# Transformer trunk with two recurrent mixers, an MLP and gated embedding

A Trainium2 kernel in Tile, and a series of changes to it. Each change is traced through the code, then its result is given.

The kernel runs 2048 tokens in four quarters of 512 through two recurrent mixers, an output projection, an MLP whose products use a Strassen scheme, and a gated per-layer embedding. Matmul operands are split into a rounded high part and a remainder, and three TensorE products per operand pair sum in a PSUM bank. Side work is written as Python generators that an `agenda` resumes at `tick()` and `half()` calls placed between matmuls, so tick numbers fix the order in which the code is traced. Weights pass through the `raw` (2 slots) and `whl` (3 slots) tags of `wp`, and results that outlive a phase go through DRAM tiles such as `mixd` and `yod`. Tile orders accesses by their dependencies and grants each tag's slots in the order of first writes.

## The inputs

The reference program's inputs, by name, type and shape:

~~~text
x: float32 [1, 2048, 1024]
p: float32 [1, 1, 2048, 256]
pre_mix_norm: float32 [1, 1024]
w_in: float32 [1, 1024, 4104]
gdn_conv: float32 [1, 4, 1536]
gdn_a_log: float32 [1, 4]
gdn_dt_bias: float32 [1, 4]
gdn_norm: float32 [1, 128]
hgrn_lb_logits: float32 [1, 512]
hgrn_norm: float32 [1, 128]
w_out: float32 [1, 1024, 1024]
post_mix_norm: float32 [1, 1024]
pre_mlp_norm: float32 [1, 1024]
w_mlp_up: float32 [1, 1024, 4096]
w_mlp_down: float32 [1, 4096, 1024]
post_mlp_norm: float32 [1, 1024]
w_ple_proj: float32 [1, 256, 1024]
ple_norm: float32 [1, 1024]
w_ple_gate: float32 [1, 1024, 1024]
~~~

## The kernel

This version passes the check below. Parts that the changes do not touch are left out, as marked.

~~~python
from contextlib import ExitStack
from functools import partial
import numpy as np
import concourse.bass as bass
import concourse.tile as tile
from concourse import mybir
from concourse._compat import with_exitstack
F32 = mybir.dt.float32
F32R = mybir.dt.float32r
BF16 = mybir.dt.bfloat16
U32 = mybir.dt.uint32
AF = mybir.ActivationFunctionType
ALU = mybir.AluOpType
AX = mybir.AxisListType
PSUM = bass.MemoryType.PSUM
DRAM = bass.MemoryType.DRAM
P = 128
T = 2048
D = 1024
KD = D // P
QT = 512
NQ = T // QT
NC = QT // P
FF = 4096
PLE = 256
EPS = 1e-6
LEVELS = (1, 2, 4, 8, 16, 32, 64)
SB = 32
NB = P // SB
GR = P // (NC * NB)
GC = SB // GR
R_PREMIX, R_POSTMIX, R_PREMLP, R_POSTMLP, R_PLE = 0, 8, 16, 24, 32
R_GNORM, R_HNORM, R_LB, R_CONV = 40, 41, 42, 46
N_ROWS = R_CONV + 48
C_IDENT, C_NEG, C_UNIT, C_MASK = 0, 1, 3, 4
N_CONST = C_MASK + len(LEVELS)
OUT_ORDER = ("00 01 02 03 04 05 06 07 17 16 15 12 13 14 10 11 20 21 30 22 31 23 32 24 33 34 25 26 27 35 36 37")
SHARE = 6
TOGETHER = ((1, 7), (1, 6))
OUT_STEPS = (1, 5) + tuple(range(7, 20)) + (20, 26)
OUT_LAST = (1, 4) + tuple(range(5, 18)) + (19, 23)
MLP_STEPS = (1, 5) + tuple(range(7, 25, 2))
AMID_STEPS = (1, 5) + tuple(range(12, 39, 3))
A_STEPS = ((3, 6, 7, 8, 9, 10, 12, 14) + tuple(range(16, 24)) + (24, 26, 28, 30, 32, 34, 36)
           + tuple(o for c in range(38, 54, 4) for o in (c, c + 1.5, c + 2.5))
           + (53, 55, 57, 59, 60, 61, 63, 64))
I_STEPS = (22,)
B_STEPS = (24, 26, 28, 30, 32, 34, 36, 38, 40, 42, 44, 45, 46, 48, 50, 52, 53, 54, 56, 57)
A_AHEAD = (-8, -6)
A_FIRST = (3, 7, 8, 8, 9, 10, 12, 14) + tuple(range(16, 24)) + (24, 26, 29, 32, 34, 36, 37)
A_LAST = (A_STEPS[:16] + (24, 25, 27, 28, 29, 30, 31) + tuple(range(32, 44))
          + (44, 46, 48, 49, 50, 51, 53, 54))
B_LAST = tuple(range(24, 34)) + (35, 36, 37, 39, 41, 42, 43, 44, 46, 47)
LAST = 44
EMBED_STEPS = (tuple(range(2, 14, 2)) + tuple(range(20, 32, 2)) + tuple(range(36, 48, 2)) + tuple(range(52, 60, 2))
               + tuple(range(66, 78)))
def constants():
    j = np.arange(P)[:, None]
# ... lines 59 to 72 left out
def trunk(ctx, tc, x, xT, pT, vecs, w_in, w_ab, gdn_a_log, gdn_dt_bias, w_out, w_up, w_down,
          w_ple, w_gate, consts, out):
    nc = tc.nc
    V, S, G, PE = nc.vector, nc.scalar, nc.gpsimd, nc.tensor
    cp = ctx.enter_context(tc.tile_pool(name="cp", bufs=1))
    ra = ctx.enter_context(tc.tile_pool(name="ra", bufs=10))
    wctx = ctx.enter_context(ExitStack())
    wp = wctx.enter_context(tc.tile_pool(name="wp", bufs=3, side="right"))
    st = ctx.enter_context(tc.tile_pool(name="st", bufs=2))
    sm = ctx.enter_context(tc.tile_pool(name="sm", bufs=3))
    dr = ctx.enter_context(tc.tile_pool(name="dr", bufs=1, space=DRAM))
    pm = ctx.enter_context(tc.tile_pool(name="pm", bufs=2, space=PSUM))
    pp = ctx.enter_context(tc.tile_pool(name="pp", bufs=4, space=PSUM))
    ph = pp
    po = ctx.enter_context(tc.tile_pool(name="po", bufs=2, space=PSUM))
    def bank(name, pool=None):
        return (pool or pm).tile([P, QT], F32, tag="ps", name=name)
    def blk(c):
        return slice(c * P, (c + 1) * P)
    mixers = ctx.enter_context(ExitStack())
    cm = mixers.enter_context(tc.tile_pool(name="cm", bufs=1))
    cst = cm.tile([P, N_CONST, P], F32, name="cst")
    rows = cp.tile([N_ROWS, P], F32, name="rows")
    dec = cp.tile([4, 2], F32, name="dec")
# ... lines 97 to 100 left out
    cols = cp.tile([P, N_ROWS], F32, name="cols")
    ple_w = cp.tile([P, KD], F32, name="ple_w")
    def col(r):
        return cols[:, r : r + 1]
    lg = cols[:, R_LB : R_LB + 4]
    bounds = cp.tile([P, 5, 4], F32, name="bounds")
    lb, lb1, ha, hna, hb = (bounds[:, i] for i in range(5))
    nexpa = cp.tile([4, 1], F32, name="nexpa")
# ... lines 109 to 123 left out
    mhalf = cp.tile([P, NC], F32, name="mhalf")
    V.memset(mhalf, -0.5)
    one = cm.tile([P, P], F32, name="one")
    ones = cp.tile([P, P], F32R, name="ones")
    V.memset(one, 1.0)
    V.tensor_copy(ones, one)
    def rsqrt(v):
        G.tensor_tensor(v, v, mhalf, ALU.pow)
    def split(t, eng, raw):
        S.activation(t[:, 0], raw, AF.Copy)
        eng.tensor_tensor(t[:, 1], raw, t[:, 0], ALU.subtract)
    def weights(name, src, k=KD):
        w = wp.tile([P, 2, k, P], F32R, tag="whl", name=f"w_{name}")
        raw = wp.tile([P, k, P], F32, tag="raw", name=f"raw_{name}", bufs=2)
        nc.sync.dma_start(raw, src)
        split(w, G, raw)
        return w
    cached, sumd = {}, {}
    def keep(key, w):
        c = dr.tile([P, 2 * KD * P], F32, name=f"cache_{key}")
        nc.sync.dma_start(c, w.bitcast(F32).rearrange("p h k n -> p (h k n)"))
        cached[key] = c
    def reload(key, name):
        w = wp.tile([P, 2, KD, P], F32R, tag="whl", name=f"w_{name}")
        nc.sync.dma_start(w.bitcast(F32).rearrange("p h k n -> p (h k n)"), cached[key])
        return w
    def gemm(ps, terms):
        n = len(terms)
        for i, (a, b) in enumerate(terms):
            PE.matmul(ps, a, b, start=i == 0, stop=i == n - 1)
    def project(ps, w, xt):
        terms = []
        for k, xk in enumerate(xt):
            terms += [(w[:, 0, k, :], xk[:, 0, :]), (w[:, 0, k, :], xk[:, 1, :]), (w[:, 1, k, :], xk[:, 0, :])]
        gemm(ps, terms)
    def operand(pool, src, name, scale=None, rsb=None, raw=None, stage=None):
        if raw is None:
            raw = stage.tile([P, QT], F32, tag="ld", name=f"raw_{name}", bufs=2)
# ... lines 162 to 164 left out
        t = pool.tile([P, 2, QT], F32R, tag="ring", name=name)
        split(t, V, raw)
        return t
    def plain(t):
        return t[:, 1].bitcast(F32)
    def split_in_place(t):
        S.activation(t[:, 0], plain(t), AF.Copy)
        V.tensor_tensor(t[:, 1], plain(t), t[:, 0], ALU.subtract)
    pair, turns = [False], [0]
    def squares(acc, src, k, name, eng=V):
        if acc is None:
            acc = st.tile([P, QT], F32, tag="acc", name=f"acc_{name}", bufs=3)
            S.activation(acc, src, AF.Square)
        else:
            turns[0] += 1
            if pair[0] and turns[0] % 2:
                sq = st.tile([P, QT], F32, tag="late", name=f"sq_{name}_{k}")
            else:
                sq = st.tile([P, QT], F32, tag="sq", name=f"sq_{name}_{k}", bufs=1)
            S.activation(sq, src, AF.Square)
            eng.tensor_tensor(acc, acc, sq, ALU.add)
        return acc
    def spread(m, name):
        rd = dr.tile([1, QT], F32, name=f"rd_{name}")
        nc.sync.dma_start(rd.rearrange("o (p n) -> (o p) n", n=NC), m)
        return rd
    def spread_load(rd, name, pool=None, tag="rsb", bufs=2):
        rsb = (pool or st).tile([P, QT], F32, tag=tag, name=f"rsb_{name}", bufs=bufs)
        nc.sync.dma_start(rsb, rd.broadcast_to([P, QT]))
        return rsb
    def row_norm(acc, scale, eps, name):
        out = []
        for _ in norm_steps(acc, scale, eps, name, out.append):
            pass
        return out[0]
    def tok(q):
        return slice(q * QT, (q + 1) * QT)
    mixd = [[dr.tile([P, QT], F32, name=f"mixd{q}_{k}") for k in range(KD)] for q in range(NQ)]
    h1d = [[dr.tile([P, QT], F32, name=f"h1d{q}_{k}") for k in range(KD)] for q in range(NQ)]
    h2d = [[dr.tile([P, QT], F32, name=f"h2d{q}_{k}") for k in range(KD)] for q in range(NQ)]
    ed = [[dr.tile([P, QT], F32, name=f"ed{q}_{k}") for k in range(KD)] for q in range(NQ)]
    yod = {q: [dr.tile([P, QT], F32, name=f"yod{q}_{d}") for d in range(KD)] for q in (0, 2, 3)}
    ple_r = [None] * NQ
    def norm_steps(acc, scale, eps, name, done, pool=None):
        hl = st.tile([P, 2, QT], F32R, tag="hl", name=f"hl_{name}", bufs=1)
# ... lines 210 to 216 left out
        sd = dr.tile([1, QT], F32, name=f"sd_{name}")
        nc.sync.dma_start(sd, row)
        yield
        m = sm.tile([P, NC], F32, tag="m", name=f"m_{name}")
# ... lines 221 to 225 left out
        rd = dr.tile([1, QT], F32, name=f"rd_{name}")
        nc.sync.dma_start(rd.rearrange("o (p n) -> (o p) n", n=NC), m)
        done(rd)
    def stage_ple(i, name):
        raw = wp.tile([P, KD, P], F32, tag="raw", name=f"raw_{name}", bufs=2)
        nc.sync.dma_start(raw.rearrange("p (d k) n -> p d k n", k=2),
                          w_ple[4 * i : 4 * i + 4].rearrange("d p k n -> p d k n"))
        def ready(eng):
            w = wp.tile([P, 2, KD, P], F32R, tag="whl", name=f"w_{name}")
# ... lines 235 to 239 left out
    def embed_tile(q, d, w, pt, accs, pool, bufs):
        ps = bank(f"mme_{q}_{d}")
        project(ps, w[:, :, 2 * (d % 4) : 2 * (d % 4) + 2], pt)
        e = pool.tile([P, QT], F32, tag="ld", name=f"e{q}_{d}", bufs=bufs)
# ... lines 244 to 248 left out
    turn, second = [0], []
    def next_pool():
        turn[0] += 1
        return ra if (turn[0] - 1) % 28 < 10 else second[0]
    xin = {}
    def mix_operands(q):
        xin[q] = []
        for k in range(KD):
            t = next_pool().tile([P, 2, QT], F32R, tag="ring", name=f"mixT{q}_{k}")
            nc.sync.dma_start(plain(t), mixd[q][k])
            split_in_place(t)
            xin[q].append(t)
            yield
    order = [(int(s[0]), int(s[1])) for s in OUT_ORDER.split()]
    load_of, last_use, tile_of = [], [], []
    for j, (q, d) in enumerate(order):
        recent = [n for n in range(len(tile_of)) if tile_of[n] == d and n in load_of[-SHARE:]]
        if not recent:
            recent = [len(tile_of)]
# ... lines 268 to 270 left out
        last_use[recent[0]] = j
    staged_out, ready = {}, {}
    def ready_at(n):
        return 0 if n < 3 else sorted(last_use[:n])[n - 3] + 1
    def stage_at(n):
        return 0 if n < 4 else ready_at(n - 2) + 1
    def stage_out(n):
        staged_out[n] = wp.tile([P, KD, P], F32, tag="raw", name=f"raw_out{n}", bufs=2)
        nc.sync.dma_start(staged_out[n], w_out[tile_of[n]])
    def ready_out(n):
        ready[n] = wp.tile([P, 2, KD, P], F32R, tag="whl", name=f"w_out{n}")
        split(ready[n], V, staged_out.pop(n))
    clock, agenda = [0], {}
    def tick():
        for gen in agenda.pop(clock[0], ()):
            next(gen, None)
        clock[0] += 1
    def half():
        for gen in agenda.pop(clock[0] - 0.5, ()):
            next(gen, None)
    with ExitStack() as ectx:
        es = ectx.enter_context(tc.tile_pool(name="es", bufs=1))
        with tc.manual_schedule(engines={mybir.EngineType.SP, mybir.EngineType.Activation, mybir.EngineType.DVE}):
            ple0 = stage_ple(0, "plea0")
            praw = [es.tile([P, 2, QT], F32, name=f"praw{q}") for q in range(2)]
            nc.sync.dma_start(praw[0], pT[:, tok(0)].rearrange("(k p) t -> p k t", p=P))
            rows4 = x[tok(0), :].rearrange("(p c) d -> p c d", c=NC)
            xs = es.tile([P, NC, D], F32, name="xs")
# ... lines 299 to 306 left out
            xraw = es.tile([P, KD, QT], F32, name="xraw")
            def load_xraw(ks):
                for k in ks:
                    nc.sync.dma_start(xraw[:, k : k + 2],
                                      xT[k * P : (k + 2) * P, tok(0)].rearrange("(k p) t -> p k t", p=P))
# ... lines 312 to 314 left out
            ss = sm.tile([P, NC], F32, tag="ss", name="ss_x0")
# ... lines 316 to 335 left out
            def scale_x(k):
                if k < KD:
                    V.scalar_tensor_tensor(xraw[:, k], xraw[:, k], col(R_PREMIX + k), rsb, ALU.mult, ALU.mult)
            def put_x():
                k = len(xts[0])
                xts[0].append(operand(ra, None, f"xt0_{k}", raw=xraw[:, k]))
# ... lines 342 to 353 left out
    with mixers as mctx:
        mp = mctx.enter_context(tc.tile_pool(name="mp", bufs=1))
        m2 = mctx.enter_context(tc.tile_pool(name="m2", bufs=2))
        def flat(t):
            return t.rearrange("p a b -> p (a b)")
        def mt(name, tag, bufs=1, shape=(P, NC, P)):
            return mp.tile(list(shape), F32, tag=tag, name=name, bufs=bufs)
        hist = mp.tile([P, 12, 3], F32, name="hist")
        bound = mp.tile([P, 12, 3], F32, name="bound")
        V.memset(bound, 0.0)
        um = {lev: mp.tile([P, NC // 2, P], F32, name=f"um{lev}") for lev in (5, 6)}
        part = {lev: mp.tile([P, NC // 2, P], F32, name=f"part{lev}") for lev in (5, 6)}
        xt_full = mp.tile([P, NC, P], F32, name="xt_full")
# ... lines 367 to 369 left out
        for h in range(8):
            s0 = mp.tile([P, P], F32, tag=f"S{h}", name=f"S{h}_0", bufs=2)
            G.memset(s0, 0.0)
            state[h] = s0
        def x_scale(q):
            ss2 = sm.tile([P, 2, NC], F32, tag="ss2", name=f"ss2_x{q}")
            rows4 = x[tok(q), :].rearrange("(p c) d -> p c d", c=NC)
            halves, loaded = [(c, a) for c in range(NC) for a in range(2)], []
            for i in range(len(halves) + 1):
                if i < len(halves):
                    c, a = halves[i]
                    t = m2.tile([P, QT], F32, tag="ld", name=f"xs{q}_{c}_{a}", bufs=2)
# ... lines 382 to 388 left out
            ss = sm.tile([P, NC], F32, tag="ss", name=f"ss_x{q}")
# ... lines 390 to 394 left out
        def stage(name, src, k=KD):
            raw = wp.tile([P, k, P], F32, tag="raw", name=f"raw_{name}", bufs=2)
            nc.sync.dma_start(raw, src)
            def ready():
                w = wp.tile([P, 2, k, P], F32R, tag="whl", name=f"w_{name}")
                split(w, V, raw)
                return w
            return ready
        def decays(ps, q):
            gb = mt(f"gb_{q}", "gb", 1, (36, QT))
            sp = m2.tile([4, QT], F32, tag="tmp", name=f"sp_{q}")
            se = m2.tile([4, QT], F32, tag="th", name=f"se_{q}")
# ... lines 407 to 417 left out
            gd = dr.tile([4, QT], F32, name=f"gd{q}")
# ... lines 419 to 429 left out
            gcol = sm.tile([P, NC, 36], F32, tag="gcol", name=f"gcol_{q}", bufs=2)
# ... lines 431 to 433 left out
        def boundary():
            w = cols[:, R_CONV : R_CONV + 36].rearrange("p (t j) -> p t j", t=3)
            V.tensor_tensor(bound, hist, w[:, 0, :, None].broadcast_to([P, 12, 3]), ALU.mult)
            for tap, n in ((1, 2), (2, 1)):
                t = sm.tile([P, 12, n], F32, tag="bt", name=f"bt{tap}", bufs=1)
                V.tensor_tensor(t, hist[:, :, tap:], w[:, tap, :, None].broadcast_to([P, 12, n]), ALU.mult)
                V.tensor_tensor(bound[:, :, :n], bound[:, :, :n], t, ALU.add)
        def conv_silu(ps, j, name, tag, bufs, back):
            acc = m2.tile([P, QT], F32, tag="tmp", name=f"acc_{name}")
# ... lines 443 to 448 left out
            y = m2.tile([P, QT], F32, tag=tag, name=f"y_{name}", bufs=bufs)
# ... lines 450 to 457 left out
        def by_pair(t):
            return t.rearrange("p (n two) i -> p n two i", two=2)
        def odd_back(t):
            return t.rearrange("p (n two b i) -> p n two b i", two=2, b=NB, i=SB)[:, :, 1, ::-1]
        def odd(t):
            return t.rearrange("p (n two b i) -> p n two b i", two=2, b=NB, i=SB)[:, :, 1]
        def even(t):
            return t.rearrange("p (n two i) -> p n two i", two=2, i=P)[:, :, 0]
        def turned(src, name, pool=None):
            ps = bank(f"t_{name}", pool)
            for c in range(NC):
                PE.transpose(ps[:, blk(c)], src[:, blk(c)], ident)
            return ps
        def gate(ps, name):
            zt = m2.tile([P, QT], F32, tag="zt", name=f"zt_{name}", bufs=4)
            S.activation(zt, ps, AF.Silu)
            return zt
        def finish(q, h, pso, zt, extra, eps, n):
            og = st.tile([P, QT], F32, tag="late", name=f"og_{n}")
            sq = st.tile([P, QT], F32, tag="acc", name=f"osq_{n}", bufs=3)
# ... lines 478 to 490 left out
        def rows_of(g):
            return slice(g * SB, (g + 1) * SB)
        def gdn_mixer(q, h, live):
# ... lines 494 to 500 left out
            cd = sm.tile([P, NC], F32, tag="cd", name=f"cd_{n}")
            tail = sm.tile([P, NC], F32, tag="tail", name=f"tail_{n}")
# ... lines 503 to 513 left out
            ssk = sm.tile([P, NC], F32, tag="ssk", name=f"ssk_{n}")
            rk = sm.tile([P, NC], F32, tag="rk", name=f"rk_{n}")
            both_cc = sm.tile([P, 2, NC], F32, tag="cc", name=f"cc_{n}")
            cc, ncc = both_cc[:, 0], both_cc[:, 1]
            inv = sm.tile([P, NC], F32, tag="inv", name=f"inv_{n}")
            psk = turned(kT, f"k{n}", pp)
            ktail = mt(f"kt_{n}", "ktail", 2)
            for c in range(NC):
                junk = m2.tile([P, P], BF16, tag="jk", name=f"jk_{n}_{c}")
# ... lines 523 to 536 left out
            q2 = m2.tile([P, QT], F32, tag="q2", name=f"q2_{n}")
# ... lines 538 to 560 left out
            ud = dr.tile([NC, NB, SB, SB], F32, name=f"ud_{n}")
# ... lines 562 to 590 left out
            xd = dr.tile([NC, NB, SB, SB], F32, name=f"xd_{n}")
# ... lines 592 to 601 left out
            def pairs(out, lhsT, rhs):
                for p in range(2):
                    PE.matmul(out[:, p], lhsT[:, p], rhs[:, p], start=True, stop=True)
            def two(t):
                return t.rearrange("p (n two) i -> p n (two i)", two=2)
            def pair_bank(name):
                return bank(f"{name}_{n}", pp)[:, : QT // 2].rearrange("p (a i) -> p a i", a=2)
# ... lines 609 to 637 left out
            for c in range(NC):
# ... lines 639 to 641 left out
                r = m2.tile([P, P], F32, tag="r", name=f"r_{n}_{c}", bufs=1)
# ... lines 643 to 646 left out
                w = m2.tile([P, P], F32, tag="w", name=f"w_{n}_{c}")
# ... lines 648 to 651 left out
                s2 = mp.tile([P, P], F32, tag=f"S{h}", name=f"S_{n}_{c}", bufs=2)
# ... lines 653 to 658 left out
        def side(t, n, s, late):
            h = n // 2
            return bass.AP(t.tensor, t.offset + (s if late else 0),
                           [list(t.ap[0]), [h - s if late else h + s, 2], [2 * s, h // (2 * s)], [1, s]])
        def side_of_chunks(t, s, late):
            return bass.AP(t.tensor, t.offset + (s if late else 0),
                           [list(t.ap[0]), [QT // 2 - s if late else QT // 2 + s, 2], [P, 2], [2 * s, P // (2 * s)], [1, s]])
        def fold(dst, src, func, scale=1.0):
            for odd in range(2):
                t = src.rearrange("p (n two t) -> p n two t", two=2, t=P)[:, :, odd]
                S.activation(dst[:, odd * QT // 2 : (odd + 1) * QT // 2].rearrange("p (n t) -> p n t", t=P),
                             t[:, :, ::-1] if odd else t, func, scale=scale)
        def hgrn_mixer(q, h, live):
# ... lines 672 to 680 left out
            def by_half(t, s):
                return t.rearrange("p (a n s) -> p a n s", a=2, s=s)
# ... lines 683 to 691 left out
            for lev, s in enumerate(LEVELS):
# ... lines 693 to 718 left out
                if 2 * s < P:
                    keys = m2.tile([P, QT // 2], F32, tag="keys", name=f"keys_{n}_{lev}")
# ... lines 721 to 735 left out
            s3 = mp.tile([P, NC - 1, P], F32, tag="Sx", name=f"Sx_{n}")
            s = [state[4 + h]] + [s3[:, c] for c in range(NC - 1)]
            s.append(mp.tile([P, P], F32, tag=f"S{4 + h}", name=f"S_{n}", bufs=2))
# ... lines 739 to 755 left out
        def to_k(ps, q, h, g, b):
            g["k"] = conv_silu(ps, 4 + h, f"kg{q}_{h}", "kT", 2, True)
        def to_q(ps, q, h, g, b):
            g["q"] = conv_silu(ps, h, f"qg{q}_{h}", "qT", 2, False)
        def to_v(ps, q, h, g, b):
            g["v"] = conv_silu(ps, 8 + h, f"vg{q}_{h}", "vT", 1, True)
        def to_z(ps, q, h, g, b):
            g["z"] = gate(ps, f"zg{q}_{h}")
        def to_f(ps, q, h, g, b):
            n = f"h{q}_{h}"
            th = m2.tile([P, QT], F32, tag="th", name=f"th_{n}")
            fold(th, ps, AF.Tanh, 0.5)
            f = m2.tile([P, QT], F32, tag="f", name=f"f_{n}", bufs=1)
            qk = m2.tile([P, 2, QT], F32, tag="qk", name=f"qk_{n}")
# ... lines 770 to 772 left out
        def to_i(ps, q, h, g, b):
            iT = m2.tile([P, QT], F32, tag="tmp", name=f"iT_h{q}_{h}")
            fold(iT, ps, AF.Copy)
            b["i"] = iT
        def turn_i(q, h, b):
            n = f"h{q}_{h}"
            v = m2.tile([P, NC, P], F32, tag="v", name=f"v_{n}", bufs=2)
            S.activation(flat(v), turned(b.pop("i"), f"i{n}", ph), AF.Copy)
            b["v"] = v
            yield
        def to_hq(ps, q, h, g, b):
            fold(b["qk"][:, 0], ps, AF.Silu)
        def to_hg(ps, q, h, g, b):
            b["z"] = gate(ps, f"gh{q}_{h}")
        KINDS = ((4, to_k), (0, to_q), (8, to_v), (12, to_z), (16, to_f), (20, to_i), (24, to_hq), (28, to_hg))
        decay = {}
        works = []
        def at(t, gen, offsets):
            for o in offsets:
                agenda.setdefault(t + o, []).append(gen)
        def call(t, fn):
            def once():
                fn()
                yield
            at(t, once(), (0,))
        STEPS = SPT = 3
        for q in range(NQ):
            works.append((f"ab{q}", "ab", w_ab, q, None, None, None, None))
            for h in range(4):
                g, b = {}, {}
                t = SPT * len(works)
                for j, then in KINDS:
                    works.append((f"{j}_{q}_{h}", f"in{j + h}", w_in[j + h], q, h, then, g, b))
                a_steps, b_steps = (A_LAST, B_LAST) if (q, h) == (NQ - 1, 3) else (A_STEPS, B_STEPS)
                if h:
                    a_steps = A_AHEAD + a_steps[2:]
                elif q == 0:
                    a_steps = A_FIRST + a_steps[len(A_FIRST) :]
                at(t, gdn_mixer(q, h, g), a_steps)
                at(t, turn_i(q, h, b), I_STEPS)
                at(t, hgrn_mixer(q, h, b), b_steps)
        last, end = t + LAST, SPT * len(works)
        at(end, mix_operands(0), (-14, -11, -3, -3, -2, -2, -1, -1))
        for n, o in enumerate((-12, -8, -4, 0, 4)):
            call(end + o, partial(stage_out, n))
        for n, o in enumerate((-6, -1, 3)):
            call(end + o, partial(ready_out, n))
        finished, held_y, square_sums = [], [], {q: None for q in range(NQ)}
        def early_outs():
            for j, (q, d) in enumerate(order):
                for n in range(3, len(tile_of)):
                    if ready_at(n) == j:
                        ready_out(n)
                for n in range(5, len(tile_of)):
                    if stage_at(n) == j:
                        stage_out(n)
                ps, w = bank(f"mmo_{q}_{d}"), ready[load_of[j]]
                for i in range(3 * KD):
                    k, term = i // 3, i % 3
                    PE.matmul(ps, w[:, term // 2, k, :], xin[q][k][:, term % 2, :], start=i == 0, stop=i == 3 * KD - 1)
                    if i % 4 == 3 and i + 1 < 3 * KD:
                        yield
                        while i > KD and held_y:
                            nc.sync.dma_start(*held_y.pop())
                y = m2.tile([P, QT], F32, tag="ld", name=f"yo{q}_{d}", bufs=2)
                S.activation(y, ps, AF.Copy)
                square_sums[q] = squares(square_sums[q], ps, d, f"o{q}")
                finished.append(j)
                held_y.append((yod[q][d], y))
                yield
        staged, split_w = {}, {}
        def stage_work(j):
            if j < len(works) and works[j][3] == 0:
                staged[j] = stage(works[j][0], works[j][2])
        def split_work(j):
            if j < len(works):
                split_w[j] = staged.pop(j)() if j in staged else reload(works[j][1], works[j][0])
        def keep_work(j):
            if works[j][3] == 0:
                keep(works[j][1], split_w[j])
        def load_x(q):
            rsb = spread_load(x_r[q], f"x{q}", m2, "rsx", 1)
            raws = {}
            def load(k):
                raws[k] = m2.tile([P, QT], F32, tag="ld", name=f"raw_xt{q}_{k}", bufs=2)
                nc.sync.dma_start(raws[k], xT[blk(k), tok(q)])
            def scale(k):
                V.scalar_tensor_tensor(raws[k], raws[k], col(R_PREMIX + k), rsb, ALU.mult, ALU.mult)
            def ready(k):
                t = ra.tile([P, 2, QT], F32R, tag="ring", name=f"xt{q}_{k}")
                split(t, V, raws.pop(k))
                xts[q].append(t)
# ... lines 865 to 868 left out
            for k in (2, 4):
                t = wp.tile([P, 2, QT], F32, tag="raw", name=f"raw_xt{q}_{k}", bufs=2)
# ... lines 871 to 885 left out
        def down_sums(g):
            a = [wp.tile([P, 2, QT], F32, tag="raw", name=f"wd{g}_{i}", bufs=2) for i in range(2)]
# ... lines 888 to 897 left out
            for i, names in enumerate((("2", "3"), ("4", "1"))):
                c = dr.tile([P, 2 * QT], F32, name=f"sumd{g}_{i}")
# ... lines 900 to 913 left out
        with tc.manual_schedule(engines={mybir.EngineType.SP}):
# ... lines 915 to 919 left out
            for j, (name, key, src, q, h, then, g, b) in enumerate(works):
# ... lines 921 to 925 left out
                terms = []
                for k, xk in enumerate(xt):
                    terms += [(w[:, 0, k, :], xk[:, 0, :]), (w[:, 0, k, :], xk[:, 1, :]), (w[:, 1, k, :], xk[:, 0, :])]
                nt = len(terms)
                for s in range(SPT):
                    for i in range(s * nt // SPT, (s + 1) * nt // SPT):
                        if i == (2 * s + 1) * nt // (2 * SPT):
                            half()
                        PE.matmul(ps, *terms[i], start=i == 0, stop=i == nt - 1)
                    if s == SPT - 1 and h is None:
                        at(clock[0], decays(ps, q), (0, 2, 3, 5) if q else (0, 2, 4, 7))
                    tick()
                    if s == SPT - 1 and h is not None:
                        then(ps, q, h, g, b)
            outs = early_outs()
            while clock[0] <= last or len(finished) * SPT < clock[0] - end:
                next(outs)
                half()
# ... lines 944 to 946 left out
            nc.sync.dma_start(*held_y.pop())
    ctx.enter_context(tc.tile_pool(name="pad", bufs=1)).tile([P, 48], F32, name="pad")
    second.append(ctx.enter_context(tc.tile_pool(name="rb", bufs=18, reuse_waits="tile")))
    f2 = ctx.enter_context(tc.tile_pool(name="f2", bufs=1, reuse_waits="tile"))
    octx = ctx.enter_context(ExitStack())
    tp = octx.enter_context(tc.tile_pool(name="tp", bufs=2, reuse_waits="tile"))
    beat = [0]
    def later(gen, offsets):
        for o in offsets:
            agenda.setdefault(clock[0] + o, []).append(gen)
    def mm(ps, a, b, start, stop):
        if beat[0] % 8 == 0:
            tick()
        beat[0] += 1
        PE.matmul(ps, a, b, start=start, stop=stop)
    def product(ps, w, xt, start=True, stop=True):
# ... lines 963 to 965 left out
        n = len(terms)
        for i, (a, b) in enumerate(terms):
            mm(ps, a, b, start and i == 0, stop and i == n - 1)
    def columns(*tiles):
        return [(t[:, 0, k, :], t[:, 1, k, :]) for t in tiles for k in range(t.shape[2])]
    def ytile(name):
        return f2.tile([P, QT], F32, tag="y", name=name, bufs=16)
    def late(src, name):
        t = st.tile([P, QT], F32, tag="late", name=name)
        nc.sync.dma_start(t, src)
        return t
    h1_r = [None] * NQ
    def rstd_steps(acc, scale, eps, name, done, pool=None, home=None, wait=False):
        hl = st.tile([P, 2, QT], F32R, tag="hl", name=f"hl_{name}", bufs=1)
        split(hl, V, acc)
        yield
        ps = bank(f"nrm_{name}", pool or pp)
        PE.matmul(ps, ones, hl[:, 0, :], start=True, stop=False)
        PE.matmul(ps, ones, hl[:, 1, :], start=False, stop=True)
        r = home() if home else st.tile([P, QT], F32, tag="rsb", name=f"r_{name}", bufs=2)
        t = st.tile([P, QT], F32, tag="sq", name=f"rr_{name}", bufs=1)
        V.tensor_scalar(acc, ps, scale, eps, ALU.mult, ALU.add)
        S.activation(r, acc, AF.Ln)
        S.activation(r, r, AF.Exp, scale=-0.5)
        S.activation(t, r, AF.Square)
        V.tensor_tensor(t, t, acc, ALU.mult)
        V.tensor_scalar(t, t, -0.5, 1.5, ALU.mult, ALU.add)
        V.tensor_tensor(r, r, t, ALU.mult)
        if wait:
            yield
        done(r)
    def row_of(rows, q):
        def store(r):
            rows[q] = dr.tile([1, QT], F32, name=f"row{len(kept_rows)}")
            kept_rows.append(rows[q])
            nc.sync.dma_start(rows[q], r[0:1, :])
        return store
# ... lines 1003 to 1034 left out
    def normed(q, ys, acc, skip, gain, dst, name, sums=None, pool=None):
# ... lines 1036 to 1041 left out
        if sums is not None:
            yield from rstd_steps(total, 1.0 / D, EPS, f"{sums}{q}", partial(h1_r.__setitem__, q), pool,
                                  lambda: tp.tile([P, QT], F32, tag="rsn", name=f"rn{q}"))
# ... lines 1045 to 1047 left out
        def y_of(d):
            y = ytile(f"yp{q}_{d}")
            nc.sync.dma_start(y, yod[q][d])
            return y
        total = yield from residual(q, y_of, rsb, lambda d: xT[blk(d), tok(q)], R_POSTMIX, h1d[q], "p", "h")
        yield from rstd_steps(total, 1.0 / D, EPS, f"h{q}", row_of(h1_r, q), po, wait=True)
    def run(gen):
        for _ in gen:
            pass
    tops = {}
    def moving(half, n, k, raw):
        x = next_pool().tile([P, 2, QT], F32R, tag="ring", name=f"t{n}_{half}_{k}")
        split(x, V, raw)
        tops[half][n].append(x)
    def start_operands(half):
        tops[half] = {n: [] for n in ("11", "3", "1", "2", "21", "4", "22")}
    first_b = {}
    def early_operands():
        start_operands(0)
        for k in range(KD // 2):
            for n, kk in (("11", k), ("21", k + KD // 2)):
                b = first_b[kk] = ytile(f"be_{kk}")
                nc.sync.dma_start(b, h1d[0][kk])
                V.scalar_tensor_tensor(b, b, col(R_PREMLP + kk), h1_r[0], ALU.mult, ALU.mult)
                moving(0, n, k, b)
                yield
    def rest_operands(rsb):
        held = []
        for k in range(KD // 2):
            b11, b21 = first_b[k], first_b[k + KD // 2]
            b12, b22 = ytile(f"b2_0_{k}"), ytile(f"b3_0_{k}")
            for b, kk in ((b12, k), (b22, k + KD // 2)):
                nc.sync.dma_start(b, h1d[1][kk])
                V.scalar_tensor_tensor(b, b, col(R_PREMLP + kk), rsb, ALU.mult, ALU.mult)
            yield
            t3 = ytile(f"b4_0_{k}")
            V.tensor_tensor(t3, b22, b12, ALU.subtract)
            V.tensor_tensor(b12, b12, b11, ALU.subtract)
            moving(0, "3", k, t3)
            yield
            t2, t4 = ytile(f"b5_0_{k}"), ytile(f"b6_0_{k}")
            V.tensor_tensor(t2, b22, b12, ALU.subtract)
            V.tensor_tensor(t4, b21, t2, ALU.subtract)
            moving(0, "4", k, t4)
            held.append((t2, b12, b22))
            yield
        for k, raws in enumerate(held):
            for n, raw in zip(("2", "1", "22"), raws):
                moving(0, n, k, raw)
                yield
# ... lines 1098 to 1124 left out
        def get():
            if not kept:
                kept.append(make())
            return kept[0]
        return get
    prep, x = None, {}
    def u_block(n, t, raw):
        x[n] = t
        split(t.rearrange("p h k n -> p h (k n)"), V, raw)
    def two_blocks(*them):
        w = wp.tile([P, 2, KD, P], F32R, tag="whl", name=f"w_u{them[0][0]}")
        halves = [w[:, :, : KD // 2], w[:, :, KD // 2 :]]
        for t, it in zip(halves, them):
            if it:
                u_block(it[0], t, it[1])
        return halves[1]
    pair[0] = True
    early = None
    made, held = {q: [None] * KD for q in range(NQ)}, {}
    mix1 = mix_operands(1)
    run(mix1)
    later(mix_operands(2), range(5, 21, 2))
    later(mix_operands(3), range(12, 28, 2))
    for j, (q, d) in enumerate(order):
        if j in finished:
            made[q][d] = ytile(f"yo{q}_{d}")
            nc.sync.dma_start(made[q][d], yod[q][d])
            continue
        for n in range(2, len(tile_of)):
            if ready_at(n) == j:
                ready_out(n)
        for n in range(3, len(tile_of)):
            if stage_at(n) == j:
                stage_out(n)
        if j == len(order) - 5:
            u_raw = [wp.tile([P, 2, QT], F32, tag="raw", name=f"u_raw{i}", bufs=2) for i in range(2)]
            a1, a2 = w_up[0], w_up[FF // P // 2]
            for t, i, src in ((u_raw[0], 0, a1[:, : KD // 2]), (u_raw[1], 1, a1[:, KD // 2 :]),
                              (u_raw[0], 1, a2[:, : KD // 2]), (u_raw[1], 0, a2[:, KD // 2 :])):
                nc.sync.dma_start(t[:, i].rearrange("p (k n) -> p k n", n=P), src)
        if j == len(order) - 2:
            two_blocks(("11", u_raw[0][:, 0]), ("12", u_raw[1][:, 1]))
        if j == len(order) - 1:
# ... lines 1168 to 1173 left out
            u_block("3", b22, a21)
            later(prep, range(3 * KD // 2))
        if early is None and h1_r[0] is not None:
            early = early_operands()
            later(early, range(0, 2 * KD, 2))
        if prep is None and h1_r[1] is not None:
            run(early)
            prep = rest_operands(h1_r[1])
            later(prep, range(3 * KD // 2))
        if j in held:
            ps = held.pop(j)
        elif order[j] == TOGETHER[0]:
            held = {j + i: bank(f"mmo_{q}_{d}_{i}", pp) for i in range(len(TOGETHER))}
            sides = [columns(ready[load_of[i]]) for i in held]
            for k in range(KD):
                for i, w in zip(held, sides):
                    product(held[i], w[k : k + 1], xin[q][k : k + 1], k == 0, k == KD - 1)
            ps = held.pop(j)
        else:
            ps = bank(f"mmo_{q}_{d}", pp)
            product(ps, columns(ready[load_of[j]]), xin[q])
        y = ytile(f"yo{q}_{d}") if q < 2 else tp.tile([P, QT], F32, tag="stg", name=f"yo{q}_{d}")
        S.activation(y, ps, AF.Copy)
        acc = square_sums[q] = squares(square_sums[q], ps, d, f"o{q}")
        made[q][d] = y
        if q >= 2:
            nc.sync.dma_start(yod[q][d], y)
        if all(of != q for of, _ in order[j + 1 :]) and q < 2:
            later(normed(q, made[q], acc, lambda d, q=q: xT[blk(d), tok(q)], R_POSTMIX, h1d[q], "o", "h"),
                  OUT_LAST if q else OUT_STEPS)
        elif all(of != q for of, _ in order[j + 1 :]):
            later(rstd_steps(acc, 1.0 / D, EPS, f"o{q}", row_of(o_r, q), po, wait=True),
                  OUT_STEPS[:2] + (9,) if q == 2 else (12, 20, 24))
    u_block("2", two_blocks(("1", s1), None), a11)
    u_block("4", wp.tile([P, 2, KD // 2, P], F32R, tag="raw", name="w_u4", bufs=2), s4)
# ... lines 1209 to 1212 left out
    bp, blocks = [ctx.enter_context(tc.tile_pool(name="b2", bufs=2, reuse_waits="tile"))], [0]
    def turn_block(shape, dtype, name):
        n, blocks[0] = blocks[0], blocks[0] + 1
        return bp[0 if n % 10 < 2 else 1].tile(shape, dtype, tag="blk", name=name)
    def block(name):
        return turn_block([P, 2, KD // 2, P], F32R, name)
    NG = FF // P // 2
    def up_weights(half, g, x):
# ... lines 1221 to 1223 left out
        a = {}
        for k, src in (("11", a1[:, :kh]), ("21", a2[:, :kh]), ("22", a2[:, kh:]), ("12", a1[:, kh:])):
            a[k] = ytile(f"a{k}_{n}")
            nc.sync.dma_start(a[k].rearrange("p (k n) -> p k n", n=P), src)
        yield
        def to(k, raw):
            x[k] = block(f"wu{k}_{n}")
            split(x[k].rearrange("p h k n -> p h (k n)"), V, raw)
# ... lines 1232 to 1250 left out
    STRASSEN_DOWN = True
    hidd = {}
    def keep_hidden(half, g, n, t):
        hidd[half, n, g] = dr.tile([P, QT], F32, name=f"hid{n}_{half}_{g}")
        nc.sync.dma_start(hidd[half, n, g], t)
    def down_quadrant(i, j, g):
        return w_down[blk(g + NG * j), i * D // 2 : (i + 1) * D // 2]
# ... lines 1258 to 1277 left out
        def add(new, old, ps):
            if old != new:
                c[new] = ytile(f"u{new}_{n}")
            V.tensor_tensor(c[new], c[old], ps, ALU.add)
# ... lines 1282 to 1327 left out
    if STRASSEN_DOWN:
        DOWN = (("11", "11"), ("12", "21"), ("2", "2"), ("3", "3"), ("22", "4"), ("1", "1"), ("4", "22"))
    else:
        DOWN = (("11", "11"), ("12", "21"), ("21", "11"), ("22", "21"), ("11", "12"), ("12", "22"), ("21", "12"),
                ("22", "22"))
    ND = len(DOWN) * NG
    LOOK = 3
    ring = {}
    def down_pair(half, j):
        if j >= ND:
            return
        wn, hn = DOWN[j // NG]
        g = j % NG
        a = turn_block([P, 2, QT], F32R, f"da_{half}_{j}")
        if len(wn) == 2:
            raw = ytile(f"dr_{half}_{j}")
            nc.sync.dma_start(raw, down_quadrant(int(wn[0]) - 1, int(wn[1]) - 1, g))
        else:
            raw = plain(a)
            tile, at = sumd[wn, g]
            nc.sync.dma_start(raw, tile[:, at * QT : (at + 1) * QT])
        b = turn_block([P, 2, QT], F32R, f"db_{half}_{j}")
        nc.sync.dma_start(plain(b), hidd[half, hn, g])
        split(a, V, raw)
        split_in_place(b)
        ring[half, j] = a, b
    def down_pairs(half):
        for j in range(LOOK):
            down_pair(half, j)
            yield
    def down(half, between):
# ... lines 1359 to 1361 left out
        def close(s, tiles):
            for d, t in enumerate(tiles):
                acc[s] = squares(acc[s], t, f"{len(y)}_{d}", f"y{qs[s]}", G)
        def end(s, pool):
            ys = y["11"] + y["21"] if s == 0 else y["12"] + y["22"]
            later(normed(qs[s], ys, acc[s], lambda d, q=qs[s]: h1d[q][d], R_POSTMLP, h2d[qs[s]], "y", pool=pool),
                  MLP_STEPS if s else AMID_STEPS)
        def copies(ps, n):
            y[n] = [ytile(f"y{n}_{half}_{d}") for d in range(4)]
            for t, b in zip(y[n], ps):
                S.activation(t, b, AF.Copy)
        def sums(ps, n, m):
            new = y[m] if n == m else [ytile(f"y{n}_{half}_{d}") for d in range(4)]
            for t, u, b in zip(new, y[m], ps):
                V.tensor_tensor(t, u, b, ALU.add)
            y[n] = new
        for i, (wn, hn) in enumerate(DOWN):
            first = STRASSEN_DOWN or i % 2 == 0
            final = STRASSEN_DOWN or i % 2 == 1
            if first:
                odd = (i if STRASSEN_DOWN else i // 2) % 2
                ps = [bank(f"d{half}_{i}_{d}", (pm, pm, po, po)[d] if odd else pp) for d in range(4)]
            for g in range(NG):
                j = i * NG + g
                if j == 2:
                    next(stored.pop(0), None)
                ple_bank[0] = pp if odd else pm
                for gen in between.get(ND - j, ()):
                    next(gen, None)
                down_pair(half, j + LOOK)
                a, b = ring.pop((half, j))
                for d in range(4):
                    mm(ps[d], a[:, 0, blk(d)], b[:, 0, :], first and g == 0, False)
                    mm(ps[d], a[:, 0, blk(d)], b[:, 1, :], False, False)
                    mm(ps[d], a[:, 1, blk(d)], b[:, 0, :], False, final and g == NG - 1)
            if STRASSEN_DOWN:
                if i == 0:
# ... lines 1399 to 1425 left out
    def gate_operands(q):
        xin[q] = []
        for k in range(KD):
            t = next_pool().tile([P, 2, QT], F32R, tag="ring", name=f"h2T{q}_{k}")
# ... lines 1430 to 1434 left out
    def gate_weights(half, d):
# ... lines 1436 to 1440 left out
        for k in range(2):
            raw = ytile(f"rg_{half}_{d}_{k}")
            nc.sync.dma_start(raw.rearrange("p (k n) -> p k n", n=P), w_gate[d][:, k * KD // 2 : (k + 1) * KD // 2])
            t = block(f"wg_{half}_{d}_{k}")
            split(t.rearrange("p h k n -> p h (k n)"), V, raw)
            gated[half, d].append(t)
    def first_gates():
        for d in range(2):
            gate_weights(0, d)
            yield
# ... lines 1451 to 1455 left out
    bp.append(ctx.enter_context(tc.tile_pool(name="bp", bufs=8, side="right", reuse_waits="tile")))
    run(gen)
    x = nxt
    def late_embedding(qs):
        views = lambda t: t.rearrange("p h (k n) -> p h k n", n=P)
        w, pts = [], {q: [] for q in qs}
        def get(name, to, src):
            raw = ytile(f"raw_{name}")
            nc.sync.dma_start(raw.rearrange("p (d k n) -> p d k n", k=2, n=P) if to is w else raw, src)
            to.append(next_pool().tile([P, 2, QT], F32R, tag="ring", name=name))
            split(to[-1], V, raw)
# ... lines 1467 to 1470 left out
        for i in range(KD // 2):
            get(f"w_ple{i}", w, w_ple[2 * i : 2 * i + 2].rearrange("d p k n -> p d k n"))
            yield
        accs, store = {q: None for q in qs}, None
        for q in qs:
            for d in range(KD):
                if store:
                    nc.sync.dma_start(*store)
                ps = bank(f"mme_{q}_{d}", ple_bank[0])
                project(ps, views(w[d // 2])[:, :, 2 * (d % 2) : 2 * (d % 2) + 2], pts[q])
                e = ytile(f"e{q}_{d}")
                S.activation(e, ps, AF.Copy)
                accs[q] = squares(accs[q], ps, d, f"e{q}", G)
                store = ed[q][d], e
                yield
        nc.sync.dma_start(*store)
        for q in qs:
            yield from norm_steps(accs[q], 1.0 / D, EPS, f"e{q}", partial(ple_r.__setitem__, q), ple_bank[0])
# ... lines 1489 to 1587 left out
def tiles(w):
    k, n = w.shape
    return w.reshape(k // P, P, n // P, P).transpose(2, 1, 0, 3)
def kernel(x, p, pre_mix_norm, w_in, gdn_conv, gdn_a_log, gdn_dt_bias, gdn_norm, hgrn_lb_logits,
# ... lines 1592 to 1612 left out
    for name, v in given:
        v = np.ascontiguousarray(v)
        arrays[f"in_{name}_dram"] = v
        args.append(nc.dram_tensor(f"in_{name}_dram", v.shape, mybir.dt.from_np(v.dtype),
                                   kind="ExternalInput").ap())
    args.append(nc.dram_tensor("out_0_dram", (D, T), F32, kind="ExternalOutput").ap())
# ... lines 1619 to 1623 left out
~~~

## The check

Each version is built for the chip and then run in the instruction-level simulator with its race detector on. The run must end, and the outputs must be finite and agree with the reference within bounds. A version can fail by a data race (a PSUM bank conflict among them), a semaphore race, a deadlock, NaN or inf, wrong values, a read of memory that it has not written, or a refusal by the build. The simulator fills memory that was never written with NaN and refuses most reads of bytes that still belong to an earlier tile. Tile gives a tile its slot at its first write; tiles of one tag take their slots in the order in which the code first writes them, while other ready work may be reordered; a deadlock over slots is found when the kernel is built.

## Change 1, to the kernel above

~~~diff
--- before.py
+++ after.py
@@ -37,7 +37,7 @@
 OUT_ORDER = ("00 01 02 03 04 05 06 07 17 16 15 12 13 14 10 11 20 21 30 22 31 23 32 24 33 34 25 26 27 35 36 37")
 SHARE = 6
 TOGETHER = ((1, 7), (1, 6))
-OUT_STEPS = (1, 5) + tuple(range(7, 20)) + (20, 26)
+OUT_STEPS = (1, 5) + tuple(range(7, 20)) + (22, 30)
 OUT_LAST = (1, 4) + tuple(range(5, 18)) + (19, 23)
 MLP_STEPS = (1, 5) + tuple(range(7, 25, 2))
 AMID_STEPS = (1, 5) + tuple(range(12, 39, 3))
@@ -280,6 +280,12 @@
     def ready_out(n):
         ready[n] = wp.tile([P, 2, KD, P], F32R, tag="whl", name=f"w_out{n}")
         split(ready[n], V, staged_out.pop(n))
+    def ready_halves(n):
+        ready[n] = wp.tile([P, 2, KD, P], F32R, tag="whl", name=f"w_out{n}")
+        raw = staged_out.pop(n)
+        for sl in (slice(0, KD // 2), slice(KD // 2, KD)):
+            split(ready[n][:, :, sl], V, raw[:, sl])
+            yield
     clock, agenda = [0], {}
     def tick():
         for gen in agenda.pop(clock[0], ()):
@@ -816,13 +822,13 @@
         for n, o in enumerate((-12, -8, -4, 0, 4)):
             call(end + o, partial(stage_out, n))
         for n, o in enumerate((-6, -1, 3)):
-            call(end + o, partial(ready_out, n))
+            at(end + o, ready_halves(n), (0, 1))
         finished, held_y, square_sums = [], [], {q: None for q in range(NQ)}
         def early_outs():
             for j, (q, d) in enumerate(order):
                 for n in range(3, len(tile_of)):
                     if ready_at(n) == j:
-                        ready_out(n)
+                        at(clock[0], ready_halves(n), (0, 1))
                 for n in range(5, len(tile_of)):
                     if stage_at(n) == j:
                         stage_out(n)
~~~

The change splits each early w_out tile in two halves over consecutive ticks through `ready_halves` and moves the last two `OUT_STEPS` offsets later. Two things are to be checked: whether a `stage_out` traced before a second half can wait for that `raw` slot without a cycle, and whether `h1_r[0]` is set early enough that `early` exists when `run(early)` is reached.

At tick `end`, `stage_out(3)` runs before tile 1's second half. `raw` has two slots, so `raw_out3` waits for `raw_out1`. That half needs only a loaded tile and the `whl` slot taken a tick earlier, no later SP DMA.

Now count ticks from the second output loop: three per output, output 7 first. Quarter 0's `normed` starts from tick 3, so its closing `rstd_steps` splits `hl_h0` at 25 and runs its matmuls, then sets `h1_r[0]`, at 33. `early` exists from output 19; `h1_r[1]` comes at 27 + 23 = 50.

Quarter 1 starts from 27: `hl_o1` is split at 28, `nrm_o1` multiplied at 31. `hl` has one slot, so `hl_o1` waits for the `nrm_h0` matmuls to release `hl_h0`. Both `nrm_` banks are `ps` tiles of `pp`, written in code order, `nrm_o1` first. `nrm_o1` needs `hl_o1`: the circle closes. Output 18's bank queues behind, so `w_out11`, `w_out12` and `w_out13` keep `w_out14` out, and `raw_out14` and `raw_out15` keep `raw_out16` out.

Verdict: it deadlocks.

Result: the version deadlocked.

~~~text
DeadlockException: Deadlock detected!
Tile w_out14_12787 (needed by I-12788, InstActivation from kernel.py::133) is waiting for a slot of tag 'whl' of pool 'wp' (bufs=3); all of that tag's slots are held by w_out11_12448, w_out12_12512, w_out13_12571.
Tile raw_out16_12846 (needed by I-12847, InstDMACopy from kernel.py::279) is waiting for a slot of tag 'raw' of pool 'wp' (bufs=2); all of that tag's slots are held by raw_out14_12574, raw_out15_12618.
Tile hl_o1_12670 (needed by I-12671, InstActivation from kernel.py::133) is waiting for a slot of tag 'hl' of pool 'st' (bufs=1); all of that tag's slots are held by hl_h0_12633.
If the tiles on a line above must be live at the same time, raise bufs= for their tag or give some of them another tag.
  line 1625, in kernel: with tile.TileContext(nc) as tc:
~~~

## Change 2, to the kernel above

~~~diff
--- before.py
+++ after.py
@@ -37,7 +37,7 @@
 OUT_ORDER = ("00 01 02 03 04 05 06 07 17 16 15 12 13 14 10 11 20 21 30 22 31 23 32 24 33 34 25 26 27 35 36 37")
 SHARE = 6
 TOGETHER = ((1, 7), (1, 6))
-OUT_STEPS = (1, 5) + tuple(range(7, 20)) + (20, 26)
+OUT_STEPS = (1, 5) + tuple(range(7, 20)) + (28, 32)
 OUT_LAST = (1, 4) + tuple(range(5, 18)) + (19, 23)
 MLP_STEPS = (1, 5) + tuple(range(7, 25, 2))
 AMID_STEPS = (1, 5) + tuple(range(12, 39, 3))
@@ -280,6 +280,12 @@
     def ready_out(n):
         ready[n] = wp.tile([P, 2, KD, P], F32R, tag="whl", name=f"w_out{n}")
         split(ready[n], V, staged_out.pop(n))
+    def ready_halves(n):
+        ready[n] = wp.tile([P, 2, KD, P], F32R, tag="whl", name=f"w_out{n}")
+        raw = staged_out.pop(n)
+        for sl in (slice(0, KD // 2), slice(KD // 2, KD)):
+            split(ready[n][:, :, sl], V, raw[:, sl])
+            yield
     clock, agenda = [0], {}
     def tick():
         for gen in agenda.pop(clock[0], ()):
@@ -816,13 +822,13 @@
         for n, o in enumerate((-12, -8, -4, 0, 4)):
             call(end + o, partial(stage_out, n))
         for n, o in enumerate((-6, -1, 3)):
-            call(end + o, partial(ready_out, n))
+            at(end + o, ready_halves(n), (0, 1))
         finished, held_y, square_sums = [], [], {q: None for q in range(NQ)}
         def early_outs():
             for j, (q, d) in enumerate(order):
                 for n in range(3, len(tile_of)):
                     if ready_at(n) == j:
-                        ready_out(n)
+                        at(clock[0], ready_halves(n), (0, 1))
                 for n in range(5, len(tile_of)):
                     if stage_at(n) == j:
                         stage_out(n)
@@ -1175,7 +1181,7 @@
             later(prep, range(3 * KD // 2))
         if early is None and h1_r[0] is not None:
             early = early_operands()
-            later(early, range(0, 2 * KD, 2))
+            later(early, range(0, 12, 2))
         if prep is None and h1_r[1] is not None:
             run(early)
             prep = rest_operands(h1_r[1])
~~~

The change splits early w_out tiles in two halves over consecutive ticks, moves the last two `OUT_STEPS` offsets to 28 and 32, and gives `early_operands` six scheduled steps instead of eight. Two things are to be checked: whether both halves of `ready[n]` are written before the matmuls that read it, and whether all of `first_b` is filled before `rest_operands` reads it.

`at(end + o, ready_halves(n), (0, 1))` writes tiles 0, 1 and 2 at ticks -6/-5, -1/0 and 3/4 from `end`. Outputs 0, 1 and 2 begin at 0, 3 and 6. Inside `early_outs`, tile n is registered at output n - 2, so its halves come at ticks 3(n - 2) and 3(n - 2) + 1, and output n reads it from tick 3n. The last, tile 7, is written at 15 and 16, before the loop ends at 21. Each matmul is traced after both halves.

Counted from the second output loop, quarter 0's last step is at 3 + 32 = 35, in output 18, so `early` starts at output 19. Six resumes, at 36 to 46, fill `first_b` for 0, 4, 1, 5, 2, 6. `h1_r[1]` is set at 27 + 23 = 50, and `run(early)` then traces 3 and 7 before `rest_operands` is created.

The one `hl` slot is taken by `hl_o1` at 28 and released by `nrm_o1` at 31; `hl_h0` follows, with its bank at 35. The `pp` banks of outputs 16 and 17 and of `nrm_o1` are released without that bank, so it gets a slot.

Verdict: it passes the check.

Result: the version passed the check.

## Change 3, to the kernel above

~~~diff
--- before.py
+++ after.py
@@ -812,10 +812,10 @@
                 at(t, turn_i(q, h, b), I_STEPS)
                 at(t, hgrn_mixer(q, h, b), b_steps)
         last, end = t + LAST, SPT * len(works)
-        at(end, mix_operands(0), (-14, -11, -3, -3, -2, -2, -1, -1))
-        for n, o in enumerate((-12, -8, -4, 0, 4)):
+        at(end, mix_operands(0), (-12, -10, -3, -3, -2, -2, -2, -1))
+        for n, o in enumerate((-12, -10, -5, -2, 1)):
             call(end + o, partial(stage_out, n))
-        for n, o in enumerate((-6, -1, 3)):
+        for n, o in enumerate((-6, -3, 0)):
             call(end + o, partial(ready_out, n))
         finished, held_y, square_sums = [], [], {q: None for q in range(NQ)}
         def early_outs():
@@ -1143,8 +1143,8 @@
     made, held = {q: [None] * KD for q in range(NQ)}, {}
     mix1 = mix_operands(1)
     run(mix1)
-    later(mix_operands(2), range(5, 21, 2))
-    later(mix_operands(3), range(12, 28, 2))
+    later(mix_operands(2), range(8, 24, 2))
+    later(mix_operands(3), range(18, 34, 2))
     for j, (q, d) in enumerate(order):
         if j in finished:
             made[q][d] = ytile(f"yo{q}_{d}")
~~~

The change retimes the `mix_operands(0)` steps and the `stage_out` and `ready_out` calls around `end`, and starts `mix_operands` for quarters 2 and 3 later. Two things are to be checked: whether `xin[3]` holds all eight tiles before the first quarter 3 product, and whether each `whl` and `raw` slot taken around `end` is released without depending on a later SP DMA.

In the second output loop `mm` ticks every eighth matmul, so an output of 24 matmuls takes three ticks, output 7 first. `mix_operands(3)` is resumed at ticks 18, 20 and so on to 32, and each resume appends one tile, eight in all. The first quarter 3 output, `30`, is entry 18 of `order`, eleven outputs after 7, so it starts at tick 33. `xin[3]` is full one tick earlier.

Counted from `end`, `ready_out` runs at -6, -3 and 0. A work takes three ticks, so the `whl` tiles still to be read are the last two works', then the last work's and `w_out0`, then `w_out0` and `w_out1`. The third slot is freed by matmuls already traced. `raw_out2` at -5 waits for `raw_out0`, read at -6; `raw_out3` at -2 for `raw_out1`, read at -3; `raw_out4` at 1 for `raw_out2`, read at 0. Output 0 needs the `mixT0` tiles, whose loads are all traced by -1. Their `ra` slots taken at -3, -2 and -1, two, three and one, are those of `xt` tiles whose last matmuls, three per tile and eight per tick in the last work, are already traced. No wait reaches a later SP DMA.

Verdict: it passes the check.

Result: the version passed the check.

## Change 4, on top of change 3

~~~diff
--- before.py
+++ after.py
@@ -944,7 +944,6 @@
                 next(outs)
                 tick()
             outs.close()
-            nc.sync.dma_start(*held_y.pop())
     ctx.enter_context(tc.tile_pool(name="pad", bufs=1)).tile([P, 48], F32, name="pad")
     second.append(ctx.enter_context(tc.tile_pool(name="rb", bufs=18, reuse_waits="tile")))
     f2 = ctx.enter_context(tc.tile_pool(name="f2", bufs=1, reuse_waits="tile"))
~~~

The change removes the `nc.sync.dma_start(*held_y.pop())` that follows `outs.close()`, leaving the pops inside `early_outs` as the only stores from `held_y`. Two things are to be checked: whether the `yod` tile of the last entry in `finished` is written before `made` reloads it, and whether `held_y` holds no tile still needed when `m2` closes.

`early_outs` yields six times per output: at i = 3, 7, 11, 15, 19 and after `held_y.append`. The closing loop calls `next(outs)` twice per tick, so an output takes three ticks. The last head starts eight works before `end`, so `end` is `t + 24` and `last` is `end + 20`. The loop stops at `end + 21` with seven outputs finished, and the generator rests at output 6's final yield.

A pop happens only while a following output runs, after its yields at i = 11, 15 or 19. Output 5's entry leaves during output 6; output 6's own entry was appended just before that last yield, and `outs.close()` ends the generator there. No DMA now writes `yod[0][6]`. The second loop finds 6 in `finished` and loads `made[0][6]` from it, so every element of that tile is unwritten memory, on a chip as well.

The `ld` tile left in `held_y` has one access, the `S.activation` that writes it, since `squares` reads `ps`. Nothing needs it when `m2` closes.

Verdict: it produces NaN or inf.

Result: the version produced NaN or inf.

~~~text
NonfiniteError: yod0_6_231 has 65536 nan elements, 100%
~~~

## Change 5, on top of change 3

~~~diff
--- before.py
+++ after.py
@@ -832,8 +832,6 @@
                     PE.matmul(ps, w[:, term // 2, k, :], xin[q][k][:, term % 2, :], start=i == 0, stop=i == 3 * KD - 1)
                     if i % 4 == 3 and i + 1 < 3 * KD:
                         yield
-                        while i > KD and held_y:
-                            nc.sync.dma_start(*held_y.pop())
                 y = m2.tile([P, QT], F32, tag="ld", name=f"yo{q}_{d}", bufs=2)
                 S.activation(y, ps, AF.Copy)
                 square_sums[q] = squares(square_sums[q], ps, d, f"o{q}")
~~~

The change removes the loop in `early_outs` that stores from `held_y` during the following output's matmuls, leaving the single pop after `outs.close()`. Two things are to be checked: whether every `yod` tile listed in `finished` is written before `made` reloads it, and whether the `y` tile popped at the end still owns its `ld` slot in `m2`.

Each output appends `(yod[q][d], y)` to `held_y`, and outputs take three ticks because `outs` is resumed twice per tick over six yields. `end` is `t + 24` and `last` is `t + 44`, so the loop runs 21 ticks and `finished` holds outputs 0 to 6, all of quarter 0. With the inner loop gone `held_y` grows to seven entries, and the one remaining `held_y.pop()` takes the newest, `yod[0][6]`.

`yod[0][0]` to `yod[0][5]` therefore have no writer. The second loop meets 0 in `finished` first and issues `nc.sync.dma_start(made[q][d], yod[q][d])` from `yod[0][0]`, a DRAM tile that was never written. The five that follow are in the same state, and a chip would read stale bytes there too.

The popped `y` is the last `ld` tile written in `m2`. The tag has two slots, no later `ld` tile is taken before the pop, and the DMA is traced before the pool closes, so that tile still owns its slot. The second place holds; the missing stores decide.

Verdict: it produces NaN or inf.

Result: the version produced NaN or inf.

~~~text
NonfiniteError: yod0_0_225 has 65536 nan elements, 100%
~~~
